# A change to a kernel

A Trainium2 kernel in raw Bass. Each change is traced through the code before it is run; then its result is given, and at the end why.

## The inputs

From the reference program:

~~~python
D_MODEL = 1024
BATCH = 1
SEQ = 256
DEPTH = 2
N_MIXERS = 2
N_A_LAYERS = (DEPTH + N_MIXERS - 1) // N_MIXERS
N_B_LAYERS = DEPTH // N_MIXERS
ATTN_HEAD_DIM = 128
ATTN_HEADS = D_MODEL // ATTN_HEAD_DIM
MOBA_BLOCK = 256
MOBA_TOPK = 3
Q_CHUNK = 128
ROPE_THETA = 10000.0
SSM_EXPAND = 2
SSM_D_INNER = SSM_EXPAND * D_MODEL
SSM_HEAD_DIM = 64
SSM_HEADS = SSM_D_INNER // SSM_HEAD_DIM
SSM_GROUPS = 8
SSM_HEADS_PER_GROUP = SSM_HEADS // SSM_GROUPS
SSM_STATE = 128
SSM_CONV = 4
SSM_CHUNK = 128
SSM_CONV_DIM = SSM_D_INNER + 2 * SSM_GROUPS * SSM_STATE
SSM_IN_DIM = SSM_D_INNER + SSM_CONV_DIM + SSM_HEADS
D_FF = 2816
EPS = 1e-6
DEPTH_2 = 1
HG_HEADS = 8
HG_DK = 128
HG_DV = D_MODEL // HG_HEADS
HG_CHUNK = 64
RET_HEADS = 8
RET_DV = D_MODEL // RET_HEADS
RET_DK = RET_DV // 2
RET_CHUNK = 128
ROPE_BASE = 10000.0
HG_Q = HG_HEADS * HG_DK
HG_V = HG_HEADS * HG_DV
RET_Q = RET_HEADS * RET_DK
RET_V = RET_HEADS * RET_DV
D_IN = sum(SPLITS)
_drawn_inputs = setup_inputs
def setup_inputs(seed=0):
    out = dict(first_inputs(seed))
    for name, value in second_inputs(seed + 1).items():
        if name != "x":
            out[name + "_2"] = value
    return out
def setup_inputs(seed=0):
    import zlib
    import numpy as np
    out = dict(_drawn_inputs(seed))
    spreads = {}
    factors = {'attn_q_norm': 4.641,
     'attn_k_norm': 5.414,
     'ssm_conv_b': 3.041,
     'norm_g_2': 6.492,
     'b_ada_2': 6.115,
     'hg_lb_logits_2': 8.0,
     'hg_norm_g_2': 8.0,
     'ret_norm_g_2': 8.0}
    for name, (base, spread) in spreads.items():
        noise = np.random.default_rng([zlib.crc32(name.encode()), seed]).standard_normal(out[name].shape)
        drawn = base * np.exp(spread * noise) if base else spread * noise
        out[name] = __import__('jax').numpy.asarray(drawn.astype(out[name].dtype))
    for name, factor in factors.items():
        out[name] = (out[name] * factor).astype(out[name].dtype)
    return out
~~~

## The kernel

This version passes the check below. Parts that the changes do not touch are left out, as marked.

~~~python
from contextlib import ExitStack
import numpy as np
import concourse.bass as bass
from concourse import mybir
F32 = mybir.dt.float32
R32 = mybir.dt.float32r
I32 = mybir.dt.int32
U32 = mybir.dt.uint32
ALU = mybir.AluOpType
ACT = mybir.ActivationFunctionType
X_AXIS = mybir.AxisListType.X
P = 128
SEQ = 256
TT = SEQ // P
D = 1024
KD = D // P
FF = 2816
FC = 256
NFC = FF // FC
# ... lines 20 to 22 left out
SCALE = HD ** -0.5
# ... lines 24 to 27 left out
SH = 32
# ... lines 29 to 35 left out
HG_C = 64
# ... lines 37 to 40 left out
SLOTS = 3
BUSY_BEFORE_X, BUSY_AFTER_X = 10, 4
BUSY_BEFORE_XN = 8
UNIT = 4 * 512
# ... lines 45 to 49 left out
def first_constants():
    i = np.arange(P)
    ident = np.eye(P)
# ... lines 53 to 63 left out
def second_constants():
# ... lines 65 to 81 left out
    keep = np.broadcast_to((np.arange(SEQ) % HG_C != 0) * 1.0, (P, SEQ))
# ... lines 83 to 98 left out
FFNS = ("ffn1_0", "ffn2_0", "ffn1_1", "ffn2_1")
FIRST_UNIT, UNITS = {}, 0
for _name, _n in STAGES:
    FIRST_UNIT[_name] = UNITS
    UNITS += _n
def place(unit, step=0, per=0):
    return unit + per * step, unit % SLOTS, unit // SLOTS + per // SLOTS * step
def build(nc, w, out):
    with ExitStack() as ctx:
        sems = {}
        def sem(name):
            if name not in sems:
                sems[name] = ctx.enter_context(nc.semaphore(name))
            return sems[name]
        counts = {}
        def in_order(engine, name):
            def order(*instructions):
                for i in instructions:
                    i.then_inc(sem(name), 1)
                counts[name] = counts.get(name, 0) + len(instructions)
                engine.wait_ge(sem(name), counts[name])
            return order
        top = [-(-nc.sbuf_base // 64) * 64]
        def at(offset, name, shape, dt=F32):
            t = nc.alloc_sbuf_tensor_at(name, shape, dt, offset=offset)
            size = int(np.prod(shape[1:])) * 4
            assert offset + size <= nc.sbuf_usable_end, (name, offset + size - nc.sbuf_usable_end)
            return t, offset + -(-size // 64) * 64
        def keep(name, shape, dt=F32):
            t, top[0] = at(top[0], name, shape, dt)
            return t
        def region(start):
            end = [start]
            def take(name, shape, dt=F32):
                t, end[0] = at(end[0], name, shape, dt)
                return t
            return take, end
        x = keep("x", [P, TT, D])
        hT = keep("hT", [P, KD, 2, SEQ], R32)
        hT_hi, hT_lo = hT[:, :, 0, :], hT[:, :, 1, :]
        raw = keep("raw", [P, SLOTS, UNIT])
# ... lines 140 to 150 stand in the diff
        cols = keep("cols", [P, P])
        taps = keep("taps", [P, P])
        sumsq = keep("sumsq", [P, 2, TT])
        meansq = keep("meansq", [P, TT])
# ... lines 155 to 162 stand in the diff
        gain2 = keep("gain2", [P, KD])
        silu_c = keep("silu_c", [P, KD])
        WORK = -(-top[0] // 128) * 128
        psum = ctx.enter_context(nc.psum_tensor("psum", [P, 8, 512], F32))
# ... lines 167 to 169 left out
        ident, ones = c1("ident"), c1("ones")
# ... lines 171 to 173 left out
        start, start_end = region(WORK + 8192)
# ... lines 175 to 178 left out
        angle = start("angle", [P, 2, TT, HALF])
        turns = start("turns", [P, 2, TT, HALF])
# ... lines 181 to 186 stand in the diff
        oT_lo = (r("oT_lo", [P, 4, SEQ], R32), hT_lo[:, 4:8, :])
        r, r_end = region(WORK + 8192)
        late_start = (nc.sbuf_usable_end - 6 * 1024) // 64 * 64
        rope_c = {}
        late, _ = region(late_start)
        for name in ("q", "k"):
            for part in ("cos", "sin"):
                rope_c[name, part] = late(f"{name}_{part}", [P, TT, 2, HALF])
# ... lines 195 to 227 left out
        head_rows, _ = at(r2_end[0] - 4 * SEQ, "head_rows", [P, SEQ])
        step_rows, _ = at(r2_end[0] - 8 * SEQ, "step_rows", [2 * SH, 2 * SEQ])
# ... lines 230 to 248 left out
        ada = zoned("sum", "ada", [P, 3 * D], offset=12 * D)
# ... lines 250 to 294 left out
        def load_unit(sp, unit, halves, step=0, per=0):
            n, slot, turn = place(unit, step, per)
            if unit >= SLOTS:
                sp.wait_ge(sem("lo_ready"), n - (SLOTS - 1))
            for dst, src in halves:
                sp.dma_start(dst, src).then_inc(sem(f"landed_{slot}"), 16)
        def step_weights(part, slot):
            return part[:, slot, 0:2 * SH * KD].rearrange("p (k n) -> p k n", k=KD)
        def split_hi(act, unit, step=0, per=0):
            if unit >= UNITS:
                return
            n, slot, turn = place(unit, step, per)
            act.wait_ge(sem(f"landed_{slot}"), 16 * PARTS * (turn + 1))
            if unit >= SLOTS:
                act.wait_ge(sem("unit_used"), n - (SLOTS - 1))
            to, src = w_hi[:, slot, :], raw[:, slot, :]
            if unit == FIRST_UNIT["ssm_dt"]:
                to, src = (step_weights(part, slot)[:, :, 0:SH] for part in (w_hi, raw))
            act.activation(to, src, ACT.Copy).then_inc(sem("hi_ready"), 1)
        def split_lo(dve, unit, step=0, per=0):
            if unit >= UNITS:
                return
            n, slot, _ = place(unit, step, per)
            dve.wait_ge(sem("hi_ready"), n + 1)
            to, src, hi = w_lo[:, slot, :], raw[:, slot, :], w_hi[:, slot, :]
            if unit == FIRST_UNIT["ssm_dt"]:
                to = step_weights(w_hi, slot)[:, :, SH:2 * SH]
                src, hi = (step_weights(part, slot)[:, :, 0:SH] for part in (raw, w_hi))
            dve.tensor_tensor(to, src, hi.bitcast(F32), ALU.subtract).then_inc(sem("lo_ready"), 1)
        def raw_unit(slot):
            return raw[:, slot, :].rearrange("p (k n) -> p k n", k=4)
# ... lines 326 to 333 left out
        def use_unit(pe, unit, step=0, per=0):
            n, slot, _ = place(unit, step, per)
            pe.wait_ge(sem("lo_ready"), n + 1)
            return (w_hi[:, slot, :].rearrange("p (k n) -> p k n", k=4),
                    w_lo[:, slot, :].rearrange("p (k n) -> p k n", k=4))
        def pair_banks(c):
            b = 2 * (c % 2)
            return (b, b + 1)
        def linear_unit(pe, unit, k0, tiles, a_hi, a_lo, banks, ready=None):
            hi, lo = use_unit(pe, unit)
# ... lines 344 to 358 left out
            m.then_inc(sem("unit_used"), 1)
        def last_by_tokens(pe, unit, tiles, a_hi, a_lo, banks, first_done):
            hi, lo = use_unit(pe, unit)
# ... lines 362 to 369 left out
                m.then_inc(sem("unit_used" if t else first_done), 1)
        def turned_chunk(pe, unit, banks, ready=None, between=None):
            for j in range(2):
                hi, lo = use_unit(pe, unit + j)
                tiles = [(c, psum[:, banks[c // 2], (c % 2) * SEQ:(c % 2 + 1) * SEQ], slice(c * P, (c + 1) * P))
                         for c in range(4)]
                for kk in range(4):
                    k = 4 * j + kk
                    if ready:
                        pe.wait_ge(sem(ready[0] + "_hi"), ready[1] + k + 1)
                    for c, to, cs in tiles:
                        pe.matmul(to, hi[:, kk, cs], hT_hi[:, k, :], start=k == 0 and c % 2 == 0, stop=False,
                                  skip_group_check=True)
                        pe.matmul(to, lo[:, kk, cs], hT_hi[:, k, :], start=False, stop=False, skip_group_check=True)
                for kk in range(4):
                    k = 4 * j + kk
                    if ready:
                        pe.wait_ge(sem(ready[0]), ready[1] + k + 1)
                    for c, to, cs in tiles:
                        m = pe.matmul(to, hi[:, kk, cs], hT_lo[:, k, :], start=False, stop=k == KD - 1,
                                      skip_group_check=True)
                m.then_inc(sem("unit_used"), 1)
                if j == 0 and between:
                    between()
        def turned_x_bank(n, k):
            banks = {0: (2, 3, 4, 6, 7), 2: (4, 5, 6, 7, 2), 4: (2, 7, 4, 6, 5), 5: (2, 3, 4, 5, 6), 6: (2, 5, 4, 6, 7)}.get(n, (2, 3, 4, 6, 5))
            return banks[k if k < 2 else k // 2 + 1]
        def turned_x(n, k):
            at_ = (k % 2) * SEQ if k >= 2 else 0
# ... lines 399 to 412 left out
        def norm_act(act, n, gain, deferred, late_unit=UNITS):
            if not deferred:
                squares(act, n)
                act.wait_ge(sem("rstd"), rstd_count(n, 0))
                for cs in HALVES:
                    act.activation(xn[:, 0, cs], x[:, 0, cs], ACT.Copy, scale=rstd[:, 0:1]).then_inc(sem("xn_0"), 1)
# ... lines 419 to 423 left out
        def hT_hi_tiles(act, n, gain, ks):
            for k in ks:
                act.wait_ge(sem("xT"), KD * n + last_of_bank(k) + 1)
                act.activation(hT_hi[:, k, :], turned_x(n, k), ACT.Copy, scale=col(gain[0], gain[1] + k))\
                   .then_inc(sem("hT_hi"), 1)
        def hT_lo_tiles(dve, n, gain, ks):
            for k in ks:
                dve.wait_ge(sem("hT_hi"), KD * n + last_of_bank(k) + 1)
                dve.scalar_tensor_tensor(hT_lo[:, k, :], turned_x(n, k), col(gain[0], gain[1] + k),
                                         hT_hi[:, k, :].bitcast(F32), ALU.mult, ALU.subtract).then_inc(sem("hT"), 1)
        BY_TILE = (4, 6)
        def rstd_count(n, t=0):
            return n + sum(m < n for m in BY_TILE) + t + 1
        def tokenwise_norm_pool(pool, n):
# ... lines 438 to 440 left out
            for t in range(TT):
# ... lines 442 to 444 left out
                pool.tensor_tensor(rstd[:, ts], meansq[:, ts], neg_half[:, ts], ALU.pow).then_inc(sem("rstd"), 1)
        def norm_pool(pool, n):
            order = in_order(pool, "gpsimd_order")
            pool.wait_ge(sem("sumsq"), 4 * n + 2)
            order(pool.tensor_scalar(meansq[:, :], sumsq[:, 0, :], 1.0, EPS, ALU.mult, ALU.add))
# ... lines 450 to 465 stand in the diff
                dve.wait_ge(sem("rstd"), rstd_count(n, 1))
                for cs in HALVES:
                    dve.tensor_scalar(xn[:, 1, cs], x[:, 1, cs], rstd[:, 1:2], None, ALU.mult).then_inc(sem("xn_1"), 1)
# ... lines 469 to 479 left out
        def norm_pe(pe, n, deferred, xn_before=0):
# ... lines 481 to 490 left out
            for k in range(KD):
                for t in range(TT):
# ... lines 493 to 495 left out
                        else:
                            pe.wait_ge(sem("x_in"), 16 * TT)
# ... lines 498 to 589 stand in the diff
            def last_down(u, c):
                hi, lo = (part[:, u % SLOTS, :].rearrange("p (k n) -> p k n", k=2) for part in (w_hi, w_lo))
                pe.wait_ge(sem("lo_ready"), u + 1)
                pe.wait_ge(sem("ffn_hidT"), done + c + 1)
                for h in range(2):
                    cs = slice(512 * h, 512 * h + 512)
# ... lines 596 to 748 stand in the diff
                                             ALU.mult, ALU.add).then_inc(sem("x_added"), 1)
        def start_sp(sp):
            for t in range(TT):
                sp.dma_start(x[:, t, :], w["x"][0, t * P:(t + 1) * P, :]).then_inc(sem("x_in"), 16)
# ... lines 753 to 757 left out
        def start_act_loads(act):
            act.dma_start(const1[:, 0:P], w["first_constants"][:, 0:P]).then_inc(sem("const1_in"), 16)
# ... lines 760 to 767 stand in the diff
            load_rows(pool, list(ROWS)[1:], "rows_in")
            pool.dma_start(taps_in[:, :], w["ssm_conv_w"][0].rearrange("t (r c) -> (t r) c", c=P))\
# ... lines 770 to 774 left out
        def angles_pool(pool):
# ... lines 776 to 783 left out
            order(pool.tensor_scalar(turns[:, :, :, :], turns[:, :, :, :], ROUND, None, ALU.subtract))
            for part in (TWO_PI_HI, TWO_PI_MID, TWO_PI_LO):
                order(pool.tensor_scalar(trig[:, :, :, :], turns[:, :, :, :], -part, 0.0, ALU.mult, ALU.add))
                order(pool.tensor_tensor(angle[:, :, :, :], trig[:, :, :, :], angle[:, :, :, :], ALU.add))
            order(pool.tensor_scalar(angle[:, 1, :, :], angle[:, 1, :, :], np.pi / 2, 0.0, ALU.add, ALU.add))
            limit = 3.1415925
            order(pool.tensor_scalar(angle[:, :, :, :], angle[:, :, :, :], -limit, None, ALU.max))
# ... lines 791 to 796 stand in the diff
            order(pool.memset(ada[:, :], 0.0))
            pool.dma_start(ada[0:1, :], w["b_ada_2"]).then_inc(sem("b_ada_in"), 16)
            for k in range(KD):
                if k >= 2:
                    pool.wait_ge(sem("ada"), ADA_PIECES * (k - 1))
                pool.dma_start(ada_in[:, k % 2, :], src[:, k, :]).then_inc(sem(f"ada_in_{k % 2}"), 16)
        def ada_dve(dve, k, piece):
            if k == 0:
                dve.wait_ge(sem("silu_c"), 1)
                dve.wait_ge(sem("b_ada_in"), 16)
            else:
                dve.wait_ge(sem("ada"), ADA_PIECES * (k - 1) + piece + 1)
            dve.wait_ge(sem(f"ada_in_{k % 2}"), 16 * (k // 2 + 1))
            cs = slice(D * piece, D * (piece + 1))
            dve.scalar_tensor_tensor(ada[:, cs], ada_in[:, k % 2, cs], silu_c[:, k:k + 1], ada[:, cs],
                                     ALU.mult, ALU.add).then_inc(sem("ada"), 1)
# ... lines 813 to 815 left out
        def start_pe(pe):
# ... lines 817 to 820 left out
            pe.transpose(psum[:, 5, 0:n], rows_in[0:n, :], ident[0:n, 0:n]).then_inc(sem("rows_turned"), 1)
            norm_pe(pe, 0, True)
            keep_busy(pe, BUSY_AFTER_X)
        def other_vectors_pe(pe):
# ... lines 825 to 827 left out
            pe.transpose(psum[:, 3, P:2 * P], taps_in[:, :], ident).then_inc(sem("rows_turned"), 1)
# ... lines 829 to 833 left out
        def start_act(act):
# ... lines 835 to 838 left out
            def first_hi(k):
                cs = slice(k * UNIT // 4, (k + 1) * UNIT // 4)
                act.activation(w_hi[:, 0, cs], raw[:, 0, cs], ACT.Copy).then_inc(sem("first_hi" if k < 3 else "hi_ready"), 1)
            hT_hi_tiles(act, 0, ("ffn1_norm", 0), (0, 1))
            act.wait_ge(sem("first_in"), 16 * PARTS)
            first_hi(0)
            first_hi(1)
# ... lines 846 to 855 stand in the diff
            act.wait_ge(sem("cols"), 3)
            act.activation(silu_c[:, :], col("c_2", 0, KD), ACT.Silu).then_inc(sem("silu_c"), 1)
# ... lines 858 to 860 left out
        def start_dve(dve):
            dve.memset(hidT_lo[:, :, :].bitcast(F32), 0.0).then_inc(sem("zeros"), 1)
# ... lines 863 to 866 left out
            def first_lo(k):
                cs = slice(k * UNIT // 4, (k + 1) * UNIT // 4)
                if k < 3:
                    dve.wait_ge(sem("first_hi"), k + 1)
                else:
                    dve.wait_ge(sem("hi_ready"), 1)
                dve.tensor_tensor(w_lo[:, 0, cs], raw[:, 0, cs], w_hi[:, 0, cs].bitcast(F32), ALU.subtract)\
                   .then_inc(sem("first_lo" if k < 3 else "lo_ready"), 1)
            hT_lo_tiles(dve, 0, ("ffn1_norm", 0), (0, 1))
            first_lo(0)
# ... lines 877 to 886 stand in the diff
            sin, cos = trig[:, 0, :, :], trig[:, 1, :, :]
            for g, name in enumerate(("q", "k")):
                for part, half, table, sign, h in (("cos", 0, cos, 1.0, 0), ("cos", 1, cos, 1.0, 1),
                                                   ("sin", 0, sin, -1.0, 1), ("sin", 1, sin, 1.0, 0)):
                    gain = gains[:, g:g + 1, h * HALF:(h + 1) * HALF].broadcast_to([P, TT, HALF])
                    dve.scalar_tensor_tensor(rope_c[name, part][:, :, half, :], table, sign, gain, ALU.mult, ALU.mult)\
                       .then_inc(sem("rope_tables"), 1)
        def gate2_pe(pe):
            pe.wait_ge(sem("ada"), ADA_PIECES * KD)
# ... lines 896 to 939 left out
        def attn_pe(pe):
# ... lines 941 to 951 left out
            def wo_tile(j, k, ts=range(TT)):
                n = BY_ROWS[j][1]
                hi, lo = use_unit(pe, u + j)
# ... lines 955 to 962 left out
                    m.then_inc(sem("unit_used" if t else "out_part"), 1)
# ... lines 964 to 1012 left out
            act.wait_ge(sem("rstd"), rstd_count(1))
# ... lines 1014 to 1018 left out
                    act.wait_ge(sem("unit_used"), u + i + 1)
# ... lines 1020 to 1115 left out
            dve.wait_ge(sem("unit_used"), u + 3)
# ... lines 1117 to 1119 left out
                    dve.wait_ge(sem("unit_used"), u + 4)
# ... lines 1121 to 1180 left out
                dve.wait_ge(sem("unit_used"), u + units * (h + 1))
# ... lines 1182 to 1184 left out
        def add_half(dve, h, banks, ts=range(TT)):
# ... lines 1186 to 1226 left out
                m.then_inc(sem("unit_used"), 1)
# ... lines 1228 to 1270 left out
                m.then_inc(sem("unit_used"), 1)
# ... lines 1272 to 1343 left out
                act.wait_ge(sem("unit_used"), FIRST_UNIT["ssm_z"] + 2 * q + 2)
# ... lines 1345 to 1357 left out
                    act.wait_ge(sem("unit_used"), FIRST_UNIT["ssm_dt"] + 1)
# ... lines 1359 to 1373 left out
                act.wait_ge(sem("unit_used"), u + 2)
# ... lines 1375 to 1653 left out
            dve.wait_ge(sem("unit_used"), u + 6)
# ... lines 1655 to 1658 left out
                    dve.wait_ge(sem("unit_used"), u + 8)
# ... lines 1660 to 1666 left out
        NT = len(TURNED)
# ... lines 1668 to 1713 left out
                m.then_inc(sem("unit_used"), 1)
# ... lines 1715 to 1829 left out
                act.activation(hT_hi[:, k, :], h_tmp[:, k, :], ACT.Copy).then_inc(sem("hT_hi"), 1)
# ... lines 1831 to 1842 left out
                act.wait_ge(sem("unit_used"), u + 2 * c + 2)
# ... lines 1844 to 1894 left out
                act.wait_ge(sem("rstd"), rstd_count(7, t))
# ... lines 1896 to 1951 left out
            pool.wait_ge(sem("hT"), 7 * KD)
# ... lines 1953 to 2064 left out
                    dve.tensor_tensor_scan(hg_b[:, h, :], c2("keep"), hg_b[:, h, :], 0.0, ALU.mult, ALU.add)\
# ... lines 2066 to 2088 left out
                        dve.wait_ge(sem("unit_used"), FIRST_UNIT["out2"] + h + 3)
# ... lines 2090 to 2098 left out
                dve.wait_ge(sem("rstd"), rstd_count(7, t))
# ... lines 2100 to 2102 left out
            dve.wait_ge(sem("hT_hi"), 6 * KD + k + 1)
            dve.tensor_tensor(hT_lo[:, k, :], h_tmp[:, k, :], hT_hi[:, k, :].bitcast(F32), ALU.subtract)\
               .then_inc(sem("hT"), 1)
        def gate(dve, c):
            n = 2 * (CHUNKS2[c] >= GB) + CHUNKS2[c] % D // 512
            to = (gate_b if n >= 2 else gate_a)[:, :, 512 * (n % 2):512 * (n % 2 + 1)]
            dve.wait_ge(sem("in2_out"), c + 1)
            if n >= 2:
                dve.wait_ge(sem("gained"), n + 1)
            dve.tensor_tensor(to, to, sig[:, :, :], ALU.mult).then_inc(sem("gated"), 1)
# ... lines 2113 to 2199 left out
        def _(sp):
# ... lines 2201 to 2206 left out
            ffn_sp(sp, "ffn2_1", FFN2, 1)
            second_sp(sp)
        @block.gpsimd
        def _(pool):
            start_pool(pool)
            ffn_norm_pool(pool, 0)
            late_loads_pool(pool)
            angles_pool(pool)
            attn_pool(pool)
            ffn_norm_pool(pool, 2)
            ffn_norm_pool(pool, 3)
            ada_pool(pool)
            ssm_pool(pool)
            ffn_norm_pool(pool, 5)
            second_pool(pool)
        @block.scalar
        def _(act):
# ... lines 2224 to 2226 left out
            norm_act(act, 2, ("ffn2_norm", 0), True, FIRST_UNIT["ffn2_0"] - 1 + SLOTS)
# ... lines 2228 to 2237 left out
        def _(dve):
            start_dve(dve)
# ... lines 2240 to 2248 stand in the diff
            second_dve(dve)
        @block.tensor
        def _(pe):
# ... lines 2252 to 2281 left out
~~~

## The check

Each version is built for the chip and then run in the instruction-level simulator with its race detector on. The run must end, and the outputs must be finite and agree with the reference within bounds. A version can fail by a data race, a semaphore race, a deadlock, NaN or inf, wrong values, a read of memory that it has not written, or a refusal by the build. The simulator fills memory that was never written with NaN and refuses most reads of bytes that still belong to an earlier tile. The race detector takes semaphore waits and drains, with what follows from them, as order. Queue order serves between TensorE's matmuls and transposes, except in the row-tile case below; on another engine it does not order a compute instruction's write after an earlier compute instruction's read, whatever the distance. It also counts as data races, when nothing orders them, two engines on one PSUM bank and 32-partition quadrant, reads included; two matmuls from different row tiles of one tiling mode into one bank and quadrant; and two Pool instructions in which different Q7 cores both read or both write the same 16 partitions, the cores being counted from each operand's start partition. A wait on an engine's compute instruction covers its earlier compute instructions. Most reads of SBUF or PSUM bytes last written under another tensor's name are refused, padding included.

## Change 1, to the kernel above

~~~diff
--- before.py
+++ after.py
@@ -140,11 +140,8 @@
         w_hi = keep("w_hi", [P, SLOTS, UNIT], R32)
         w_lo = keep("w_lo", [P, SLOTS, UNIT], R32)
         ffn_tiles = top[0]
-        silu_g = keep("silu_g", [P, 2, SEQ])
-        hid = keep("hid", [P, 2, SEQ])
-        last_hidT_hi, _ = at(ffn_tiles, "last_hidT_hi", [P, 2, SEQ], R32)
-        last_hidT_lo, _ = at(ffn_tiles + 4 * TT * FC, "last_hidT_lo", [P, 2, SEQ], R32)
-        rstd_wide, _ = at(top[0], "rstd_wide", [P, TT, P])
+        silu_g = keep("silu_g", [P, TT, FC])
+        hid = keep("hid", [P, TT, FC])
         hidT_hi = keep("hidT_hi", [P, 2, SEQ], R32)
         hidT_lo = keep("hidT_lo", [P, 2, SEQ], R32)
         const1 = keep("const1", [P, FIRST_W])
@@ -155,8 +152,6 @@
         rstd = keep("rstd", [P, TT])
         half_rstd_and_use = keep("half_rstd_and_use", [P, TT + 1])
         half_rstd, table_use = half_rstd_and_use[:, 0:TT], half_rstd_and_use[:, TT:TT + 1]
-        rstd_row = keep("rstd_row", [P, SEQ])
-        row_ones = keep("row_ones", [P, P])
         neg_half = keep("neg_half", [P, 2 * SH])
         gate2 = keep("gate2", [P, D])
         mod_cols = keep("mod_cols", [P, 16])
@@ -181,6 +176,9 @@
         trig = start("trig", [P, 2, TT, HALF])
         norm, _ = region(WORK)
         xn = norm("xn", [P, TT, D])
+        ffn, _ = region(WORK + 7 * 8192)
+        hidT = ffn("hidT", [P, 2, SEQ])
+        hidT_parts = ((hidT_hi, hidT_lo), (ffn("odd_hidT_hi", [P, 2, SEQ], R32), ffn("odd_hidT_lo", [P, 2, SEQ], R32)))
         SEEN = (slice(0, P), slice(P, 3 * P))
         r, r_end = region(WORK)
         oT_hi = (r("oT_hi", [P, 4, SEQ], R32), hT_hi[:, 4:8, :])
@@ -450,16 +448,10 @@
             pool.wait_ge(sem("sumsq"), 4 * (n + 1))
             order(pool.tensor_tensor(meansq[:, :], meansq[:, :], sumsq[:, 1, :], ALU.add))
             pool.tensor_tensor(rstd[:, :], meansq[:, :], neg_half[:, 0:TT], ALU.pow).then_inc(sem("rstd"), 1)
-        def rstd_wide_pool(pool):
-            for t in range(TT):
-                pool.tensor_scalar(rstd_wide[:, t, :], row_ones[:, :], rstd[:, t:t + 1], 1.0, ALU.mult, ALU.mult)\
-                    .then_inc(sem("rstd_wide"), 1)
-            pool.tensor_scalar(half_rstd[:, :], rstd[:, :], 0.5, 0.0, ALU.mult, ALU.add)\
-                .then_inc(sem("rstd_wide"), 1)
         def ffn_norm_pool(pool, n):
             norm_pool(pool, n)
             pool.wait_ge(sem("rstd"), rstd_count(n))
-            rstd_wide_pool(pool)
+            pool.tensor_scalar(half_rstd[:, :], rstd[:, :], 0.5, 0.0, ALU.mult, ALU.add).then_inc(sem("half_rstd"), 1)
         def norm_dve(dve, n, gain, deferred, units=()):
             early, late = units[:-1], units[-1:]
             if not deferred:
@@ -498,92 +490,93 @@
                     m = pe.transpose(turned_x(n, k)[:, t * P:(t + 1) * P],
                                      x[:, t, k * P:(k + 1) * P], ident)
                 m.then_inc(sem("xT"), 1)
-        GATE_BANKS, UP_BANKS, RSTD_BANK = (0, 1), (2, 3), 5
+        TAIL = NFC - 1
+        BLOCKS = [(a, b) for b in range(P // 32) for a in range(P // 32)]
+        def ffn_units(f):
+            u0 = FIRST_UNIT[f]
+            return u0, u0 + 2, u0 + 4, u0 + 3 * TAIL - 2
         def ffn_sp(sp, f, names, layer):
-            u0 = FIRST_UNIT[f]
+            first, second_, loop, last = ffn_units(f)
             gate, up, down = (w[n][layer] for n in names)
             gate = gate.rearrange("(k p) n -> p k n", p=P)
             up = up.rearrange("(k p) n -> p k n", p=P)
             down = down.rearrange("(c k p) n -> p c k n", k=2, p=P)
-            def columns(u, src, c, step=0, per=0):
-                dst = raw[:, u % SLOTS, :].rearrange("p (k n) -> p k n", k=KD)
+            def gate_and_up(u, c, step=0, per=0):
                 cs = bass.ds(c * FC, FC)
-                load_unit(sp, u, [(dst[:, k:k + 4, :], src[:, k:k + 4, cs]) for k in (0, 4)], step, per)
-            def first_gate():
-                dst = raw[:, 0, :].rearrange("p (k n) -> p k n", k=KD)
-                for k in range(0, KD, 2):
-                    sp.dma_start(dst[:, k:k + 2, :], gate[:, k:k + 2, 0:FC])\
-                      .then_inc(sem("first_in" if k < 4 else "landed_0"), 16)
+                for j in range(2):
+                    dst = raw_unit((u + j) % SLOTS)
+                    load_unit(sp, u + j, [(dst[:, :, 0:FC], gate[:, 4 * j:4 * j + 4, cs]),
+                                          (dst[:, :, FC:2 * FC], up[:, 4 * j:4 * j + 4, cs])], step, per)
+            def first_unit():
+                dst = raw_unit(0)
+                for k in (0, 2):
+                    for side, src in enumerate((gate, up)):
+                        sp.dma_start(dst[:, k:k + 2, FC * side:FC * (side + 1)], src[:, k:k + 2, 0:FC])\
+                          .then_inc(sem("landed_0" if k else "first_in"), 16)
+                dst = raw_unit(1)
+                load_unit(sp, 1, [(dst[:, :, 0:FC], gate[:, 4:8, 0:FC]), (dst[:, :, FC:2 * FC], up[:, 4:8, 0:FC])])
             def down_rows(u, c, step=0, per=0):
                 dst = raw[:, u % SLOTS, :].rearrange("p (k n) -> p k n", k=2)
                 rows = down[:, bass.ds(c, 1), :, :].rearrange("p c k n -> p (c k) n")
                 load_unit(sp, u, [(dst[:, k:k + 1, :], rows[:, k:k + 1, :]) for k in range(2)], step, per)
-            if u0:
-                columns(u0, gate, 0)
+            if first:
+                gate_and_up(first, 0)
             else:
-                first_gate()
-            columns(u0 + 1, up, 0)
-            columns(u0 + 2, gate, 1)
-            down_rows(u0 + 3, 0)
-            columns(u0 + 4, up, 1)
-            with sp.Fori(2, NFC - 1) as c:
-                columns(u0 + 5, gate, c, c - 2, 3)
-                down_rows(u0 + 6, c - 1, c - 2, 3)
-                columns(u0 + 7, up, c, c - 2, 3)
-            columns(u0 + 3 * NFC - 4, gate, NFC - 1)
-            columns(u0 + 3 * NFC - 3, up, NFC - 1)
-            down_rows(u0 + 3 * NFC - 2, NFC - 2)
-            down_rows(u0 + 3 * NFC - 1, NFC - 1)
+                first_unit()
+            gate_and_up(second_, 1)
+            with sp.Fori(0, TAIL // 2 - 1) as s:
+                for i in range(2):
+                    gate_and_up(loop + 3 * i, 2 * s + 2 + i, s, 6)
+                    down_rows(loop + 3 * i + 2, 2 * s + i, s, 6)
+            gate_and_up(last, TAIL)
+            for i in range(3):
+                down_rows(last + 2 + i, TAIL - 2 + i)
         def ffn_pe(pe, f, n, before_last=None):
-            u0, done = FIRST_UNIT[f], NFC * FFNS.index(f)
-            def columns(u, banks, step=0, per=0, ready=False, half_way=None):
-                n_, slot, _ = place(u, step, per)
-                if u:
-                    pe.wait_ge(sem("hi_ready"), n_ + 1)
-                hi, lo = (part[:, slot, :].rearrange("p (k n) -> p k n", k=KD) for part in (w_hi, w_lo))
-                sides = [(psum[:, banks[i], :].rearrange("p (s n) -> p s n", s=2), i * P) for i in range(2)]
-                def low_weights(k):
-                    for both, at_ in sides:
-                        m = pe.matmul(both[:, 0, :], lo[:, k, at_:at_ + P], hT_hi[:, k, :], start=False,
-                                      stop=k == KD - 1, skip_group_check=True)
-                    return m
-                for k in range(KD):
-                    if u == 0 and k < 6:
-                        pe.wait_ge(sem("first_hi"), k // 2 + 1)
-                    elif u == 0:
-                        pe.wait_ge(sem("hi_ready"), 1)
-                    if ready:
-                        pe.wait_ge(sem("hT"), KD * n + k + 1)
-                    for both, at_ in sides:
-                        pe.matmul(both, hi[:, k, at_:at_ + P], hT[:, k, :, :], start=k == 0, stop=False, skip_group_check=True)
-                if half_way:
-                    half_way()
-                pe.wait_ge(sem("lo_ready"), n_ + 1)
-                for k in range(KD):
-                    m = low_weights(k)
-                m.then_inc(sem("unit_used"), 1)
-            def gate(u, c, step=0, per=0):
-                pe.wait_ge(sem("ffn_read"), 2 * (done + c) - 1)
-                columns(u, GATE_BANKS, step, per)
-            def up(u, c, step=0, per=0):
-                pe.wait_ge(sem("ffn_read"), 2 * (done + c))
-                columns(u, UP_BANKS, step, per)
-            def row_of_rstd():
-                pe.wait_ge(sem("rstd_wide"), (TT + 1) * FFNS.index(f) + TT)
-                for t in range(TT):
-                    m = pe.transpose(psum[:, RSTD_BANK, t * P:(t + 1) * P], rstd_wide[:, t, :], ident)
-                m.then_inc(sem("rstd_turned"), 1)
-            def down(u, c, step=0, per=0, first=False):
+            done = NFC * FFNS.index(f)
+            first, second_, loop, last = ffn_units(f)
+            def gate_and_up(u, c, parity, step=0, per=0, ready=False):
+                banks = pair_banks(parity)
+                for j in range(2):
+                    n_, slot, _ = place(u + j, step, per)
+                    hi, lo = (part[:, slot, :].rearrange("p (k n) -> p k n", k=4) for part in (w_hi, w_lo))
+                    if u + j:
+                        pe.wait_ge(sem("hi_ready"), n_ + 1)
+                    for kk in range(4):
+                        k = 4 * j + kk
+                        if u + j == 0:
+                            pe.wait_ge(sem("first_hi" if kk < 3 else "hi_ready"), kk + 1 if kk < 3 else 1)
+                        if ready:
+                            pe.wait_ge(sem("hT_hi"), KD * n + k + 1)
+                        for t in range(TT):
+                            pe.matmul(psum[:, banks[t], :], hT_hi[:, k, t * P:(t + 1) * P], hi[:, kk, :],
+                                      start=k == 0, stop=False)
+                    for kk in range(4):
+                        k = 4 * j + kk
+                        if ready:
+                            pe.wait_ge(sem("hT"), KD * n + k + 1)
+                        for t in range(TT):
+                            pe.matmul(psum[:, banks[t], :], hT_lo[:, k, t * P:(t + 1) * P], hi[:, kk, :],
+                                      start=False, stop=False)
+                    pe.wait_ge(sem("lo_ready"), n_ + 1)
+                    for kk in range(4):
+                        k = 4 * j + kk
+                        for t in range(TT):
+                            m = pe.matmul(psum[:, banks[t], :], hT_hi[:, k, t * P:(t + 1) * P], lo[:, kk, :],
+                                          start=False, stop=k == KD - 1)
+                    m.then_inc(sem("unit_used"), 1)
+            def banks_free(c):
+                pe.wait_ge(sem("ffn_hid"), done + c - 1)
+            def down(u, c, parity, step=0, per=0, start=False):
                 n_, slot, _ = place(u, step, per)
                 pe.wait_ge(sem("lo_ready"), n_ + 1)
                 pe.wait_ge(sem("ffn_hidT"), done + c + 1)
                 hi, lo = (part[:, slot, :].rearrange("p (k n) -> p k n", k=2) for part in (w_hi, w_lo))
                 for k in range(2):
                     for t in range(TT):
-                        a, b = hidT_hi[:, k, t * P:(t + 1) * P], hidT_lo[:, k, t * P:(t + 1) * P]
+                        a, b = (part[:, k, t * P:(t + 1) * P] for part in hidT_parts[parity])
                         for h in range(2):
                             to, cs = psum[:, 4 + 2 * t + h, :], slice(512 * h, 512 * h + 512)
-                            pe.matmul(to, a, hi[:, k, cs], start=first and k == 0, stop=False)
+                            pe.matmul(to, a, hi[:, k, cs], start=start and k == 0, stop=False)
                             pe.matmul(to, a, lo[:, k, cs], start=False, stop=False)
                             m = pe.matmul(to, b, hi[:, k, cs], start=False, stop=False)
                 m.then_inc(sem("unit_used"), 1)
@@ -596,153 +589,132 @@
                     for t in range(TT):
                         for k in range(2):
                             to = psum[:, 4 + 2 * t + h, :]
-                            a, b = last_hidT_hi[:, k, t * P:(t + 1) * P], last_hidT_lo[:, k, t * P:(t + 1) * P]
+                            a, b = (part[:, k, t * P:(t + 1) * P] for part in hidT_parts[c % 2])
                             pe.matmul(to, a, hi[:, k, cs], start=False, stop=False)
                             pe.matmul(to, a, lo[:, k, cs], start=False, stop=False)
                             m = pe.matmul(to, b, hi[:, k, cs], start=False, stop=k == 1)
                         m.then_inc(sem("unit_used" if h and t else "down_part"), 1)
-            columns(u0, GATE_BANKS, ready=True)
-            columns(u0 + 1, UP_BANKS, half_way=row_of_rstd)
-            gate(u0 + 2, 1)
-            down(u0 + 3, 0, first=True)
-            up(u0 + 4, 1)
-            with pe.Fori(2, NFC - 1) as c:
-                gate(u0 + 5, c, c - 2, 3)
-                down(u0 + 6, c - 1, c - 2, 3)
-                up(u0 + 7, c, c - 2, 3)
-            gate(u0 + 3 * NFC - 4, NFC - 1)
-            up(u0 + 3 * NFC - 3, NFC - 1)
-            down(u0 + 3 * NFC - 2, NFC - 2)
-            pe.wait_ge(sem("ffn_read"), 2 * (done + NFC))
+            gate_and_up(first, 0, 0, ready=True)
+            gate_and_up(second_, 1, 1)
+            banks_free(2)
+            gate_and_up(loop, 2, 0)
+            down(loop + 2, 0, 0, start=True)
+            banks_free(3)
+            gate_and_up(loop + 3, 3, 1)
+            down(loop + 5, 1, 1)
+            with pe.Fori(1, TAIL // 2 - 1) as s:
+                for i in range(2):
+                    c = 2 * s + 2 + i
+                    banks_free(c)
+                    gate_and_up(loop + 3 * i, c, i, s, 6)
+                    down(loop + 3 * i + 2, c - 2, i, s, 6)
+            banks_free(TAIL)
+            gate_and_up(last, TAIL, TAIL % 2)
+            down(last + 2, TAIL - 2, TAIL % 2)
+            down(last + 3, TAIL - 1, (TAIL - 1) % 2)
             if before_last:
+                pe.wait_ge(sem("ffn_hid"), done + NFC)
                 before_last(pe)
-            last_down(u0 + 3 * NFC - 1, NFC - 1)
+            last_down(last + 4, TAIL)
         def ffn_act(act, f, n):
-            u0, done = FIRST_UNIT[f], NFC * FFNS.index(f)
-            def gate_part(u, c, step=0, per=0):
-                act.wait_ge(sem("unit_used"), place(u, step, per)[0] + 1)
+            done = NFC * FFNS.index(f)
+            first, second_, loop, last = ffn_units(f)
+            def silu(u, c, parity, step=0, per=0):
+                act.wait_ge(sem("unit_used"), place(u + 1, step, per)[0] + 1)
                 act.wait_ge(sem("ffn_hid"), done + c)
-                b = GATE_BANKS[0]
-                act.activation(silu_g[:, :, :], psum[:, b:b + 2, SEQ:2 * SEQ], ACT.Copy).then_inc(sem("ffn_part"), 1)
-            def up_part(u, c, step=0, per=0):
-                act.wait_ge(sem("unit_used"), place(u, step, per)[0] + 1)
-                act.wait_ge(sem("ffn_hidT"), done + c)
-                b = UP_BANKS[0]
-                act.activation(hid[:, :, :], psum[:, b:b + 2, SEQ:2 * SEQ], ACT.Copy).then_inc(sem("ffn_part"), 1)
-            def silu(c):
-                act.wait_ge(sem("gate_scaled"), done + c + 1)
-                act.activation(silu_g[:, :, :], silu_g[:, :, :], ACT.Silu).then_inc(sem("ffn_silu"), 1)
-            def hidden_hi(c, to=hidT_hi):
-                act.wait_ge(sem("ffn_hid"), done + c + 1)
-                act.activation(to[:, :, :], hid[:, :, :], ACT.Copy).then_inc(sem("ffn_hidT_hi"), 1)
-            gate_part(u0, 0)
-            split_hi(act, u0 + SLOTS)
-            up_part(u0 + 1, 0)
-            silu(0)
-            hidden_hi(0)
-            split_hi(act, u0 + 1 + SLOTS)
-            gate_part(u0 + 2, 1)
-            split_hi(act, u0 + 2 + SLOTS)
-            silu(1)
-            split_hi(act, u0 + 3 + SLOTS)
-            up_part(u0 + 4, 1)
-            hidden_hi(1)
-            split_hi(act, u0 + 4 + SLOTS)
-            with act.Fori(2, NFC - 1) as c:
-                gate_part(u0 + 5, c, c - 2, 3)
-                split_hi(act, u0 + 5 + SLOTS, c - 2, 3)
-                silu(c)
-                split_hi(act, u0 + 6 + SLOTS, c - 2, 3)
-                up_part(u0 + 7, c, c - 2, 3)
-                hidden_hi(c)
-                split_hi(act, u0 + 7 + SLOTS, c - 2, 3)
-            gate_part(u0 + 3 * NFC - 4, NFC - 1)
-            split_hi(act, u0 + 3 * NFC - 4 + SLOTS)
-            silu(NFC - 1)
-            up_part(u0 + 3 * NFC - 3, NFC - 1)
-            hidden_hi(NFC - 1, last_hidT_hi)
-            split_hi(act, u0 + 3 * NFC - 3 + SLOTS)
-            split_hi(act, u0 + 3 * NFC - 2 + SLOTS)
-        def ffn_dve(dve, f, before_last=None, with_ada=False):
-            u0, done = FIRST_UNIT[f], NFC * FFNS.index(f)
-            def gate_sum(c):
-                dve.wait_ge(sem("ffn_part"), 2 * (done + c) + 1)
-                b = GATE_BANKS[0]
-                dve.tensor_tensor(silu_g[:, :, :], psum[:, b:b + 2, 0:SEQ], silu_g[:, :, :], ALU.add)\
-                   .then_inc(sem("ffn_read"), 1)
-            def gate_scale(c):
-                dve.wait_ge(sem("ffn_read"), 2 * (done + c) + 1)
-                row = rstd_row[:, :].unsqueeze(1).broadcast_to([P, 2, SEQ])
-                dve.tensor_tensor(silu_g[:, :, :], silu_g[:, :, :], row, ALU.mult).then_inc(sem("gate_scaled"), 1)
-            def up_sum(c):
-                dve.wait_ge(sem("ffn_part"), 2 * (done + c) + 2)
-                b = UP_BANKS[0]
-                dve.tensor_tensor(hid[:, :, :], psum[:, b:b + 2, 0:SEQ], hid[:, :, :], ALU.add)\
-                   .then_inc(sem("ffn_read"), 1)
-            def times_gate(c):
-                dve.wait_ge(sem("ffn_read"), 2 * (done + c) + 2)
-                dve.wait_ge(sem("ffn_silu"), done + c + 1)
-                dve.tensor_tensor(hid[:, :, :], hid[:, :, :], silu_g[:, :, :], ALU.mult).then_inc(sem("ffn_hid"), 1)
-            def hidden_lo(c, hi=hidT_hi, lo=hidT_lo):
+                for t in range(TT):
+                    act.activation(silu_g[:, t, :], psum[:, pair_banks(parity)[t], 0:FC], ACT.Silu,
+                                   scale=rstd[:, t:t + 1]).then_inc(sem("ffn_silu"), 1)
+            def hidden_hi(c, parity):
+                act.wait_ge(sem("ffn_turned"), len(BLOCKS) * (done + c + 1))
+                act.activation(hidT_parts[parity][0][:, :, :], hidT[:, :, :], ACT.Copy).then_inc(sem("ffn_hidT_hi"), 1)
+            split_hi(act, first + SLOTS)
+            act.wait_ge(sem("rstd"), rstd_count(n))
+            silu(first, 0, 0)
+            split_hi(act, first + 1 + SLOTS)
+            split_hi(act, second_ + SLOTS)
+            hidden_hi(0, 0)
+            silu(second_, 1, 1)
+            split_hi(act, second_ + 1 + SLOTS)
+            def chunk(u, c, parity, step=0, per=0):
+                split_hi(act, u + SLOTS, step, per)
+                hidden_hi(c - 1, 1 - parity)
+                silu(u, c, parity, step, per)
+                split_hi(act, u + 1 + SLOTS, step, per)
+                split_hi(act, u + 2 + SLOTS, step, per)
+            with act.Fori(0, TAIL // 2 - 1) as s:
+                for i in range(2):
+                    chunk(loop + 3 * i, 2 * s + 2 + i, i, s, 6)
+            split_hi(act, last + SLOTS)
+            hidden_hi(TAIL - 1, (TAIL - 1) % 2)
+            silu(last, TAIL, TAIL % 2)
+            split_hi(act, last + 1 + SLOTS)
+            act.wait_ge(sem("unit_used"), last + 3)
+            hidden_hi(TAIL, TAIL % 2)
+            split_hi(act, last + 2 + SLOTS)
+            split_hi(act, last + 3 + SLOTS)
+        def ffn_dve(dve, f, before_last=None, ada=None):
+            done = NFC * FFNS.index(f)
+            first, second_, loop, last = ffn_units(f)
+            def times_gate(c, parity):
+                dve.wait_ge(sem("ffn_silu"), TT * (done + c + 1))
+                dve.wait_ge(sem("ffn_turned"), len(BLOCKS) * (done + c))
+                b = pair_banks(parity)[0]
+                dve.tensor_tensor(hid[:, :, :], psum[:, b:b + TT, FC:2 * FC], silu_g[:, :, :], ALU.mult)\
+                   .then_inc(sem("ffn_hid"), 1)
+            def turn(c):
+                dve.wait_ge(sem("ffn_hid"), done + c + 1)
+                dve.wait_ge(sem("ffn_hidT"), done + c)
+                for a, b in BLOCKS:
+                    src = hid[32 * a:32 * (a + 1), :, :].rearrange("p t (k n) -> p t k n", k=2)
+                    to = hidT[32 * b:32 * (b + 1), :, :].rearrange("p k (t n) -> p t k n", t=TT)
+                    dve.transpose(to[:, :, :, 32 * a:32 * (a + 1)], src[:, :, :, 32 * b:32 * (b + 1)])\
+                       .then_inc(sem("ffn_turned"), 1)
+            def hidden_lo(c, parity):
                 dve.wait_ge(sem("ffn_hidT_hi"), done + c + 1)
-                dve.tensor_tensor(lo[:, :, :], hid[:, :, :], hi[:, :, :].bitcast(F32), ALU.subtract)\
+                hi, lo = hidT_parts[parity]
+                dve.tensor_tensor(lo[:, :, :], hidT[:, :, :], hi[:, :, :].bitcast(F32), ALU.subtract)\
                    .then_inc(sem("ffn_hidT"), 1)
-            gate_sum(0)
-            split_lo(dve, u0 + SLOTS)
-            dve.wait_ge(sem("rstd_turned"), FFNS.index(f) + 1)
-            in_order(dve, "vector_order")(dve.tensor_copy(rstd_row[:, :], psum[:, RSTD_BANK, 0:SEQ]))
-            gate_scale(0)
-            up_sum(0)
-            times_gate(0)
-            hidden_lo(0)
-            split_lo(dve, u0 + 1 + SLOTS)
-            gate_sum(1)
-            gate_scale(1)
-            split_lo(dve, u0 + 2 + SLOTS)
-            split_lo(dve, u0 + 3 + SLOTS)
-            up_sum(1)
-            times_gate(1)
-            hidden_lo(1)
-            split_lo(dve, u0 + 4 + SLOTS)
-            if with_ada:
-                for c in range(2, NFC - 1):
-                    k, u = c - 2, u0 + 5 + SLOTS + 3 * (c - 2)
-                    gate_sum(c)
-                    gate_scale(c)
-                    ada_dve(dve, k, 0)
-                    split_lo(dve, u)
-                    ada_dve(dve, k, 1)
-                    split_lo(dve, u + 1)
-                    ada_dve(dve, k, 2)
-                    up_sum(c)
-                    times_gate(c)
-                    hidden_lo(c)
-                    split_lo(dve, u + 2)
+            split_lo(dve, first + SLOTS)
+            times_gate(0, 0)
+            turn(0)
+            split_lo(dve, first + 1 + SLOTS)
+            split_lo(dve, second_ + SLOTS)
+            hidden_lo(0, 0)
+            times_gate(1, 1)
+            turn(1)
+            split_lo(dve, second_ + 1 + SLOTS)
+            def chunk(u, c, parity, step=0, per=0, pieces=()):
+                split_lo(dve, u + SLOTS, step, per)
+                hidden_lo(c - 1, 1 - parity)
+                times_gate(c, parity)
+                turn(c)
+                for piece in pieces:
+                    ada_dve(dve, *piece)
+                split_lo(dve, u + 1 + SLOTS, step, per)
+                split_lo(dve, u + 2 + SLOTS, step, per)
+            if ada:
+                for c in range(2, TAIL):
+                    chunk(loop + 3 * (c - 2), c, c % 2, pieces=ada[c - 2::TAIL - 2])
             else:
-                with dve.Fori(2, NFC - 1) as c:
-                    gate_sum(c)
-                    gate_scale(c)
-                    split_lo(dve, u0 + 5 + SLOTS, c - 2, 3)
-                    split_lo(dve, u0 + 6 + SLOTS, c - 2, 3)
-                    up_sum(c)
-                    times_gate(c)
-                    hidden_lo(c)
-                    split_lo(dve, u0 + 7 + SLOTS, c - 2, 3)
-            gate_sum(NFC - 1)
-            gate_scale(NFC - 1)
-            dve.wait_ge(sem("rstd_wide"), (TT + 1) * (FFNS.index(f) + 1))
-            split_lo(dve, u0 + 3 * NFC - 4 + SLOTS)
-            up_sum(NFC - 1)
-            times_gate(NFC - 1)
-            hidden_lo(NFC - 1, last_hidT_hi, last_hidT_lo)
-            split_lo(dve, u0 + 3 * NFC - 3 + SLOTS)
+                with dve.Fori(0, TAIL // 2 - 1) as s:
+                    for i in range(2):
+                        chunk(loop + 3 * i, 2 * s + 2 + i, i, s, 6)
+            split_lo(dve, last + SLOTS)
+            hidden_lo(TAIL - 1, (TAIL - 1) % 2)
+            times_gate(TAIL, TAIL % 2)
+            turn(TAIL)
+            split_lo(dve, last + 1 + SLOTS)
+            hidden_lo(TAIL, TAIL % 2)
+            split_lo(dve, last + 2 + SLOTS)
             if before_last:
                 before_last(dve)
+            dve.wait_ge(sem("half_rstd"), FFNS.index(f) + 1)
             for h in range(2):
                 cs = slice(512 * h, 512 * h + 512)
                 for t in range(TT):
                     if h and t:
-                        dve.wait_ge(sem("unit_used"), u0 + 3 * NFC)
+                        dve.wait_ge(sem("unit_used"), last + 5)
                     else:
                         dve.wait_ge(sem("down_part"), 3 * FFNS.index(f) + 2 * h + t + 1)
                     dve.scalar_tensor_tensor(x[:, t, cs], psum[:, 4 + 2 * t + h, :], half_rstd[:, t:t + 1], x[:, t, cs],
@@ -760,8 +732,7 @@
             load_rows(act, ["ffn1_norm"], "const1_in")
         def start_pool(pool):
             pool.memset(neg_half[:, :], -0.5).then_inc(sem("neg_half"), 1)
-            pool.memset(row_ones[:, :], 1.0).then_inc(sem("neg_half"), 1)
-            pool.wait_ge(sem("neg_half"), 2)
+            pool.wait_ge(sem("neg_half"), 1)
         def late_loads_pool(pool):
             pool.wait_ge(sem("landed_2"), 16 * PARTS)
             pool.dma_start(const1[:, P:FIRST_W], w["first_constants"][:, P:FIRST_W]).then_inc(sem("pos_in"), 16)
@@ -791,6 +762,7 @@
             pool.tensor_scalar(angle[:, :, :, :], angle[:, :, :, :], limit, None, ALU.min)\
                 .then_inc(sem("angles"), 1)
         ADA_PIECES = 3
+        ADA_ORDER = [(k, piece) for k in range(KD) for piece in range(ADA_PIECES)]
         def ada_pool(pool):
             src = w["w_ada_2"][0].rearrange("(k p) n -> p k n", p=P)
             order = in_order(pool, "gpsimd_order")
@@ -846,10 +818,10 @@
             hT_hi_tiles(act, 0, ("ffn1_norm", 0), (2, 3))
             act.wait_ge(sem("landed_0"), 16 * PARTS)
             first_hi(2)
+            first_hi(3)
             hT_hi_tiles(act, 0, ("ffn1_norm", 0), (4, 5))
-            first_hi(3)
+            split_hi(act, 1)
             hT_hi_tiles(act, 0, ("ffn1_norm", 0), (6, 7))
-            split_hi(act, 1)
             squares(act, 0)
             split_hi(act, 2)
         def silu_c_act(act):
@@ -877,10 +849,10 @@
             first_lo(1)
             hT_lo_tiles(dve, 0, ("ffn1_norm", 0), (2, 3))
             first_lo(2)
+            first_lo(3)
             hT_lo_tiles(dve, 0, ("ffn1_norm", 0), (4, 5))
-            first_lo(3)
+            split_lo(dve, 1)
             hT_lo_tiles(dve, 0, ("ffn1_norm", 0), (6, 7))
-            split_lo(dve, 1)
             split_lo(dve, 2)
         def rope_tables_dve(dve):
             dve.wait_ge(sem("trig"), 1)
@@ -2240,9 +2212,9 @@
             ffn_dve(dve, "ffn1_0", before_last=other_vectors_dve)
             attn_dve(dve)
             norm_dve(dve, 2, ("ffn2_norm", 0), True, second_and_third("ffn2_0"))
-            ffn_dve(dve, "ffn2_0")
+            ffn_dve(dve, "ffn2_0", ada=ADA_ORDER[0:len(ADA_ORDER) // 2])
             norm_dve(dve, 3, ("ffn1_norm", KD), True, second_and_third("ffn1_1"))
-            ffn_dve(dve, "ffn1_1", with_ada=True)
+            ffn_dve(dve, "ffn1_1", ada=ADA_ORDER[len(ADA_ORDER) // 2:])
             ssm_dve(dve)
             norm_dve(dve, 5, ("ffn2_norm", KD), True, second_and_third("ffn2_1")[1:])
             ffn_dve(dve, "ffn2_1")
~~~

### Trace

1. Hunks, in order.
- Buffers: `silu_g` and `hid` become token-major `[P, TT, FC]`, still 2 KiB each. `last_hidT_*`, `rstd_wide`, `rstd_row` and `row_ones` go. `hidT`, `odd_hidT_hi` and `odd_hidT_lo` arrive at `WORK + 7 * 8192`.
- Pool norm: `half_rstd` is computed directly, under a new semaphore `half_rstd`.
- FFN on SP and PE: units hold half of K for gate and up together. Banks are (0,1) and (2,3) by parity, with down in 4 to 7.
- FFN on ACT and DVE: Silu with scale `rstd`, product, 16 block transposes (`ffn_turned`), then the high and low split.
- Start: `neg_half` is waited to 1, and `first_hi(3)`, `first_lo(3)` and the split of unit 1 move.
- `ADA_ORDER` has 24 pieces. The DVE block passes 12 to `ffn2_0` and 12 to `ffn1_1`. The printed Pool block is not in the diff.

2. Unit numbering. NFC = 11, so TAIL = 10. `ffn_units` gives 0, 2, 4, 28. The `Fori(0, 4)` covers c = 2..9, with `loop + 3 * i` and a stride of 6: units 4..27. The last group is 28, 29, then down 30, 31, 32. That makes 33, as before. Slots are unit % 3, and 6 is a multiple of 3, so they stay constant in the loop.

3. First unit. `first_in` gets two DMAs (k = 0, both sides), 32, and `landed_0` gets two, 32. With two parts per unit both waits of `16*PARTS` are met. A quarter of a unit is 512 words, one kk of `raw_unit`, matching `first_hi` 1..3 and then `hi_ready` 1. `first_lo(3)` follows it on DVE, and PE waits `lo_ready` 1 before using low weights. The order holds.

4. Could the FFN pipeline itself lock? First trips: ACT `split_hi(3)` needs `unit_used` 1, `silu(0)` needs 2, `split_hi(4)` needs 2, and `split_hi(5)` needs 3. PE has no bank wait for units 2 and 3. DVE does lo 3, the product and turn of chunk 0, then lo 4 and 5. PE unit 4 waits `ffn_hid` 1. Unit 6 (down 0) waits `ffn_hidT` 1, set by `hidden_lo(0,0)`. A middle chunk splits u+3, u+4, u+5, and each wait names a unit already reachable. At the tail, chunk 9 (u = 25) splits 28, 29 and 30. ACT then does 31, chunk 9's high part, `silu(28)` at used 30, and 32. It waits used 31 before overwriting the parity 0 operands that down 8 read. No cycle appears here.

5. Could buffers race inside the FFN? `hid` is overwritten after `ffn_turned` 16*(done+c), and `silu_g` after `ffn_hid` done+c. `hidT` is overwritten after `ffn_hidT` done+c, which follows both readers. Parity operands in the loop: `split_hi(u+3)` waits `unit_used` u+1, which covers unit u-1, the down of chunk c-3. PSUM: DVE reads the up halves only after both Silus (`TT*(done+c+1)`), so no two engines meet in one bank. PE returns to a pair after `banks_free`. These are closed by those waits.

6. Are the transposes correct and legal? Source block `hid[32a.., t, 128k+32b..]` goes to `hidT[32b.., k, 128t+32a..]`. The Trainium skill's VectorE page gives 32×32 blocks only, and 16 blocks with swapped indices form the full turn. Each has one SBUF input, so the two-quadrant hang does not apply.

7. Does scaling still agree? Silu takes rstd times gate, while up is unscaled and `half_rstd` multiplies the down sum. The token-major layout makes rstd a per-partition scalar. DVE waits `half_rstd` before using it. `rstd` is rewritten only after later square sums of x, which come after that read.

8. Who feeds the ada pieces? `ffn_dve(dve, "ffn2_0", ada=ADA_ORDER[0:12])`. At c = 2, `ada[0::8]` is pieces 0 and 8, that is (0,0) and (2,2). At c = 3 it is (0,1) and (3,0), and so on.

9. The order of these pieces raises a question of its own. (2,2) has k = 2 and waits `ada` at `3*(2-1)+2+1` = 6, but at that point only (0,0) has been issued on DVE. Slicing check: `ada[c - 2::TAIL - 2]` with TAIL - 2 = 8 is a stride of 8, so the list of 12 is taken as 0, 8; 1, 9; 2, 10; 3, 11; 4; 5; 6; 7. Index 8 is k = 8//3 = 2, piece 2. `ada` is incremented once per `ada_dve`, and only one has been issued, so a wait for 6 on the same in-order engine can never be met by that engine's later instructions. No other printed code increments `ada`.

10. The first piece (0,0) comes earlier still. It waits `silu_c` 1 and `b_ada_in` 16. `b_ada_in` comes from `ada_pool`, and in the Pool block that follows `ffn_norm_pool(pool, 2)` and `ffn_norm_pool(pool, 3)`. The latter enters `norm_pool`, which has `pool.wait_ge(sem("sumsq"), 4 * n + 2)` = 14. Norms 0, 1 and 2 account for 12 (`4*(n+1)`). Increment 13 onward belongs to norm 3.

11. Can norm 3's squares run while DVE stands in chunk 2 of `ffn2_0`? ACT must first leave `ffn_act` for `ffn2_0`. In chunk 3 it needs the units of that chunk, and PE needs `lo_ready` for them. DVE's `split_lo` u+1+3 and u+2+3 (units 8 and 9 of this FFN) stand after the ada pieces, so PE stops at unit 8 and `unit_used` stops. ACT never passes `silu` for later chunks. The body of `squares` is left out, but ACT is stopped before it and x has not been updated by `x_added` either.

12. The cycle closes: DVE waits `b_ada_in`, Pool waits `sumsq` 14, ACT waits `unit_used`, and PE waits `lo_ready` from DVE. Before this change the pieces ran only in `ffn1_1`, after norm 3, where Pool had reached `ada_pool`.

13. Remaining places. The new tensors take 6 KiB from `WORK + 57344`. The zone offsets of `ada_in` are left out, so an overlap there cannot be judged. Every one of the three is written before it is read in each FFN. The `neg_half` wait of 1 matches its single memset.

14. Weighing. The FFN rewrite traces clean through `ffn1_0`, attention code is untouched, and the stop in `ffn2_0` is certain on every schedule. Even with Pool reordered, step 9's wait for 6 would hold DVE. An overlap in the unseen zones is only possible. The forecast is that the run will stop with DVE, Pool, ACT and PE waiting on each other.

Verdict before the run: it deadlocks (chance of passing: 3 in 100).

### Result

The version deadlocked.

~~~text
DeadlockException: Deadlock detected!
simulate(): machine quiescent with 22 timeline(s) still parked — deadlock:
  Core 0: ACT waits for PE, PE waits for DVE, DVE waits for PL, PL waits for ACT.
  The program has branches, so an instruction said to be still to come may never run.
  Core 0: ACT is stuck at I-1710 (EventSemaphore, just before kernel.py:626): unit_used (Sem164) is 57 and must be >= 58. P
~~~

## Trying a fix

Steps 9 to 12 found it. `unit_used` 57, needing 58, is ACT's wait (message cut); DVE waits for Pool, so `silu_c` is past. Needed: a contiguous piece order, and `ada_pool` split around norm 3, since loading k = 6 needs `ada` 15 and `ffn2_0` supplies 12.

~~~diff
--- before.py
+++ after.py
@@ -696,5 +696,6 @@
             if ada:
                 for c in range(2, TAIL):
-                    chunk(loop + 3 * (c - 2), c, c % 2, pieces=ada[c - 2::TAIL - 2])
+                    a, b = (len(ada) * (c - 2 + i) // (TAIL - 2) for i in range(2))
+                    chunk(loop + 3 * (c - 2), c, c % 2, pieces=ada[a:b])
             else:
                 with dve.Fori(0, TAIL // 2 - 1) as s:
@@ -764,10 +765,11 @@
         ADA_PIECES = 3
         ADA_ORDER = [(k, piece) for k in range(KD) for piece in range(ADA_PIECES)]
-        def ada_pool(pool):
+        def ada_pool(pool, ks):
             src = w["w_ada_2"][0].rearrange("(k p) n -> p k n", p=P)
             order = in_order(pool, "gpsimd_order")
-            order(pool.memset(ada[:, :], 0.0))
-            pool.dma_start(ada[0:1, :], w["b_ada_2"]).then_inc(sem("b_ada_in"), 16)
-            for k in range(KD):
+            if 0 in ks:
+                order(pool.memset(ada[:, :], 0.0))
+                pool.dma_start(ada[0:1, :], w["b_ada_2"]).then_inc(sem("b_ada_in"), 16)
+            for k in ks:
                 if k >= 2:
                     pool.wait_ge(sem("ada"), ADA_PIECES * (k - 1))
@@ -2187,6 +2189,7 @@
             attn_pool(pool)
             ffn_norm_pool(pool, 2)
+            ada_pool(pool, range(KD // 2))
             ffn_norm_pool(pool, 3)
-            ada_pool(pool)
+            ada_pool(pool, range(KD // 2, KD))
             ssm_pool(pool)
             ffn_norm_pool(pool, 5)
~~~

The slice bounds 0, 1, 3, 4, 6, 7, 9, 10, 12 issue each half in order. Pool loads k = 0 to 3, needing at most `ada` 6, then does norm 3 and loads the rest, whose waits 9 to 18 are reachable. Norm 2's `sumsq` wait likely orders the earlier memset after attention. The main risk is an unseen overlap of `ada` or `ada_in` with attention buffers or the new `hidT` tensors, or a later fault that the deadlock hid. Chance of passing: 72 in 100.

The patched version passed the check.

The run confirms that the version with both cures ends and agrees with the reference. It does not test either cure alone, and the patched version was not run on a chip. The patch cures the fault: the early pieces stay in `ffn2_0`, and Pool supplies them there. The forecast's "likely orders the earlier memset after attention" leaned on left-out attention code. The run reported no race or refused read from that placement or from the new tensors.

## Why change 1 failed

The rule comes from the code's own waits: a piece moved to an earlier stage needs a feeder that reaches it without waiting for that stage, and the pieces must follow the order that their count waits on `ada` assume. The original kernel ran them only in `ffn1_1`, after norm 3 and in (k, 0..2) order. A chip would hang too, since the Trainium skill's page on debugging hangs lists unsatisfiable semaphore waits as a cause.

The trace in hindsight. The forecast was right. Steps 10 to 12 decided it. Recounted: 3*(2-1)+2+1 = 6; 4*3+2 = 14; units 8 and 9 follow the pieces; 28+5 = 33 units.

Step 9's fault is real but lies behind the first piece's wait, so the failing run never reached it. The patched version removes both.

Step 13 left open an overlap with unseen zones. The failing run stopped in `ffn2_0` and did not settle it, but the patched version keeps those buffers and passes. Step 11 leaned on the unseen `squares`, and step 3 on `PARTS` being two.

To carry over. When work fed by another engine moves to an earlier stage, check that the feeder's program reaches it before waiting on anything that stage must finish first. Also expand any strided slice of ordered pieces against their own count waits.
